# A change to a kernel

A Trainium2 kernel in raw Bass. Each change is traced through the code before it is run; then its result is given, and at the end why.

## The inputs

From the reference program:

~~~python
D_MODEL = 1024
BATCH = 1
SEQ = 256
DEPTH = 2
GRID_W = 64
CTX_LEN = 256
HEAD_DIM = 64
MIX_WIDTH = D_MODEL
N_MIX_HEADS = MIX_WIDTH // HEAD_DIM
N_DIR = 2
RET_HEADS = N_MIX_HEADS // 4
RET_WIDTH = RET_HEADS * HEAD_DIM
RET_CHUNK = 128
GDN_HEADS = N_MIX_HEADS // 4
GDN_WIDTH = GDN_HEADS * HEAD_DIM
GDN_CHUNK = 64
GDN_CONV = 5
SWA_HEADS = N_MIX_HEADS - RET_HEADS - GDN_HEADS
SWA_KV_HEADS = SWA_HEADS // 4
SWA_GROUP = SWA_HEADS // SWA_KV_HEADS
SWA_WIDTH = SWA_HEADS * HEAD_DIM
SWA_KV_WIDTH = SWA_KV_HEADS * HEAD_DIM
WINDOW = 128
ATTN_BLOCK = 128
ROPE_BASE = 10000.0
RET_COLS = 4 * RET_WIDTH
GDN_COLS = 4 * GDN_WIDTH + 2 * N_DIR * GDN_HEADS
SWA_COLS = SWA_WIDTH + 2 * SWA_KV_WIDTH
IN_COLS = RET_COLS + GDN_COLS + SWA_COLS
DENSE_FF = 2816
N_EXPERTS = 8
TOP_K = 2
EXPERT_FF = 3584
MOE_BLOCK = 128
N_DENSE_LAYERS = (DEPTH + 1) // 2
N_MOE_LAYERS = DEPTH // 2
EPS = 1e-6
kernel_name = 'hybrid_retention_deltanet_swa_moe_dit'
~~~

The reference program's inputs, by name, type and shape:

~~~text
x: float32 [1, 256, 1024]
c: float32 [1, 1024]
ctx: float32 [1, 256, 1024]
c_ctx: float32 [1024]
ada_w: float32 [2, 1024, 6144]
ada_b: float32 [2, 6144]
norm1_g: float32 [2, 1024]
w_in: float32 [2, 1024, 2832]
ret_decay: float32 [2, 2, 4]
ret_gn_g: float32 [2, 256]
gdn_conv_w: float32 [2, 5, 768]
gdn_a_log: float32 [2, 2, 4]
gdn_dt_bias: float32 [2, 2, 4]
gdn_norm_g: float32 [2, 64]
swa_sink: float32 [2, 8]
w_out: float32 [2, 1024, 1024]
norm2_g: float32 [2, 1024]
ffn_w1: float32 [1, 1024, 2816]
ffn_w3: float32 [1, 1024, 2816]
ffn_w2: float32 [1, 2816, 1024]
router_w: float32 [1, 1024, 8]
moe_w1: float32 [1, 8, 1024, 3584]
moe_w3: float32 [1, 8, 1024, 3584]
moe_w2: float32 [1, 8, 3584, 1024]
final_g: float32 [1024]
~~~

## The kernel

This version passes the check below. Parts that the changes do not touch are left out, as marked.

~~~python
from contextlib import ExitStack
import numpy as np
import concourse.bass as bass
from concourse import mybir
F32 = mybir.dt.float32
I32 = mybir.dt.int32
ALU = mybir.AluOpType
ACT = mybir.ActivationFunctionType
AX_X = mybir.AxisListType.X
P = 128
D = 1024
DT = D // P
# ... lines 13 to 19 left out
CHUNK = 64
# ... lines 21 to 23 left out
EFF = 3584
EC = EFF // 512
# ... lines 26 to 37 stand in the diff
    _at += _n
NCONST = _at
NEARLY = CONST["head_mean"][0]
# ... lines 41 to 45 left out
def const_table():
    t = np.zeros((P, NCONST), np.float32)
    def put(name, a):
        o, n = CONST[name]
        t[:, o:o + n] = np.asarray(a, np.float32).reshape(P, n)
    r = np.arange(P)
    row, col = r[:, None], r[None, :]
    same = row // CHUNK == col // CHUNK
    put("ident", np.eye(P))
    put("ones", np.ones((P, P)))
# ... lines 56 to 63 stand in the diff
    put("before", row < col)
    put("iota", np.broadcast_to(col, (P, P)))
    lv = [(col // b == row // b + 1) & ((col // b) % 2 == 1) for b in LEVELS]
    put("level0", np.stack(lv, 1))
    put("level1", np.stack([m.T for m in lv], 1))
    j = np.arange(256).reshape(2, P).T[:, :, None]
    i = np.arange(256)[None, None, :]
    put("diff", i - j)
    put("diag2", 1.0 + (i == j))
    put("band", np.where(np.abs(i - j) <= 128, 0.0, NEG))
    n = np.arange(LAT, dtype=np.float32)
    inv = np.float32(10000.0) ** (-np.arange(16, dtype=np.float32) / np.float32(16))
    f = r % 32
    ang = np.where(f[:, None] < 16, (n // 64)[None, :], (n % 64)[None, :]).astype(np.float32) * inv[f % 16][:, None]
    put("cos", np.cos(ang))
# ... lines 79 to 84 stand in the diff
class Ledger:
    def __init__(self, nc, ctx, known):
# ... lines 87 to 92 left out
    def mark(self, name, key, n=1):
        self.count[name] = self.count.get(name, 0) + n
        assert (name, key) not in self.at, (name, key)
# ... lines 96 to 101 left out
    def note(self, name, key, value):
        assert (name, key) not in self.at, (name, key)
# ... lines 104 to 106 left out
def build(nc, A, out, ctab, known):
    ctx = ExitStack()
    with ctx:
        L = Ledger(nc, ctx, known)
        mark, when = L.mark, L.when
        def sb(name, n, dt=F32):
            return ctx.enter_context(nc.sbuf_tensor(name, [P, n], dt))
        ring = sb("ring", NSLOT * SLOT)
        xT = sb("xT", DT * TOK)[:, :].rearrange("p (k n) -> p k n", k=DT)
        hbuf = sb("hT", DT * TOK)
        hT = hbuf[:, :].rearrange("p (k n) -> p k n", k=DT)
        oT = hT
        table = sb("table", NCONST)
        work = sb("work", 6192)
        gates = sb("gates", 2048)
# ... lines 122 to 132 stand in the diff
            o, n = CONST[name]
            return table[:, o:o + n] if i is None else table[:, o + i * P:o + (i + 1) * P]
        ident = const("ident")
        eps = const("eps")
# ... lines 137 to 155 left out
        assert carve.at <= 5 * SLOT
# ... lines 157 to 159 left out
        assert carve.at == 5 * SLOT
# ... lines 161 to 167 left out
        def smk(h, part):
            return grp(smask, 3 * (h % 2) + part)
# ... lines 170 to 191 left out
        sm_at = [0]
        def sml(n):
            sm_at[0] += n
            return small[:, sm_at[0] - n:sm_at[0]]
        ab = sml(64)
        spz, spe, spl = sml(32), sml(32), sml(32)
        gl = sml(32)
# ... lines 199 to 204 left out
        ssq = sml(32)
        mx, nmx, rsm, es, den = (sml(4) for _ in range(5))
# ... lines 207 to 213 stand in the diff
        def rts(n):
            rt_at[0] += n
# ... lines 216 to 221 left out
        itemf = small[:, 352:424]
        items = itemf[:, :].rearrange("p (i u t) -> p i u t", i=3, u=12)
        poolone = sb("poolone", 1)
# ... lines 225 to 228 left out
        condv = cond[:, :].rearrange("p (k n) -> p k n", k=DT)
        loads = []
        where = {}
        def load(key, s, pieces):
            loads.append((key, s, pieces))
            where[key] = s
        def wtile(ap, c0, n):
            return ap[:, c0:c0 + n].rearrange("(k p) n -> p k n", p=P)
        def kslot(s, n=512):
            return slot(s)[:, 0:DT * n].rearrange("p (k n) -> p k n", k=DT)
        def load_ada(l, n, s):
            load(("ada", l, n), s, [(kslot(s), wtile(A["ada_w"][l], n * 512, 512))])
        for l in range(2):
# ... lines 242 to 245 left out
            for n, (name, c0) in enumerate((("gqk", 1024), ("gvz", 1536), ("kvab", None), ("sq", 2064),
                                            ("rqk", 0), ("rvg", 512))):
                v = kslot(n % 3)
# ... lines 249 to 253 left out
            if l == 0:
                for i, (la, n) in enumerate([(0, n) for n in range(4, 12)] + [(1, n) for n in range(12)]):
                    load_ada(la, n, i % 2)
            for n in range(2):
                load(("wo", l, n), n, [(kslot(n), wtile(A["w_out"][l], n * 512, 512))])
# ... lines 259 to 305 left out
        def bank(key):
            return psum[L.noted("bank", key, 0)]
        def full(key):
            return when(f"bank_full{L.noted('bank', key, 0)}", key)
        def read(key):
            assert key not in was_read, key
            was_read.add(key)
            return L.sem(f"bank_read{L.noted('bank', key, 0)}"), 1
        def drained(key):
            return L.sem(f"bank_read{L.noted('bank', key, 0)}"), L.noted("turn", key, 1)
# ... lines 316 to 329 left out
        def _(sp):
# ... lines 331 to 353 left out
            def expert(item, e):
# ... lines 355 to 357 left out
                for n, (kind, c) in enumerate(STREAM):
# ... lines 359 to 368 left out
                    else:
                        dst = kslot(s)
                        src = (w1e if kind == "w1" else w3e)[:, :, c * 512:(c + 1) * 512]
                    sp.dma_start(dst, src).then_inc(moe_slot_full[s], 16)
            with sp.Fori(0, EXPERTS) as e:
                expert(e, e)
            sp.wait_ge(ints_ready, 1)
            n_over = sp.value_load(ints[0:1, 0:1], min_val=0, max_val=3)
            with sp.Fori(0, ITEMS - EXPERTS) as o:
                with sp.If(o < n_over):
                    e = sp.value_load(ints[0:1, bass.ds(o + 1, 1)], min_val=0, max_val=EXPERTS - 1)
                    expert(o + EXPERTS, e)
# ... lines 381 to 385 left out
        def _(pe):
# ... lines 387 to 392 left out
            def mm(o, w, x, start=True, stop=True):
                return nc.tensor.matmul(o, w, x, start=start, stop=stop)
            def turn(o, x, n=P):
                return nc.tensor.transpose(o, x, ident[0:n, 0:n])
            def turn_vectors(l):
                pe.wait_ge(*when(f"vec_in{l}", l))
                o = product(("vec", l))
                turn(o[:, 0:NVEC], vrows[0:NVEC, l * P:(l + 1) * P], NVEC).then_inc(*filled(("vec", l)))
            pe.wait_ge(*when("early_in", 0))
            turn_vectors(0)
# ... lines 403 to 419 stand in the diff
                        else:
                            ins.then_inc(*filled(key))
                            fill_frees(("ada", l, n), key)
            def ada_turn(l, g):
# ... lines 424 to 430 stand in the diff
                o = product(("ss", n))
                for t in range(lo // P, TT):
# ... lines 433 to 439 stand in the diff
                    ins = mm(o[:, t * P:(t + 1) * P], rstd[:, t:t + 1].to_broadcast([P, P]), ident)
                ins.then_inc(*filled(("rstd", n)))
            def by_channel(key, w, c, x, lo=0, n=None, ks=range(DT), banks=range(8)):
                o = product(key, banks)
                for k in ks:
                    if n is not None:
                        pe.wait_ge(*when("mod", (n, k)))
                    ins = mm(o[:, lo:TOK], w[:, k, c * P:(c + 1) * P], x[:, k, lo:TOK], k == ks[0], k == ks[-1])
                ins.then_inc(*filled(key))
            def by_token(key, w, c0, n, t):
                o = product(key)
                for k in range(DT):
                    ins = mm(o[:, 0:n], hT[:, k, t * P:(t + 1) * P], w[:, k, c0:c0 + n], k == 0, k == DT - 1)
                ins.then_inc(*filled(key))
            def project(l):
                for name in ("gqk", "gvz", "kvab", "sq", "rqk", "rvg"):
# ... lines 456 to 458 left out
                    w = kslot(where[name, l])
# ... lines 460 to 483 left out
            def window(l):
                q0 = 0 if l == 0 else 2
                units = [(h, t) for h in range(8) for t in range(q0, TT)]
                def score(h, t):
# ... lines 488 to 495 left out
                    mm(o[:, 0:nk], sq[p * HD:p * HD + HD, m, t * P:(t + 1) * P], skd[p * HD:p * HD + HD, m // 2, 0:nk]
                       ).then_inc(*filled(("sc", l, h, t)))
                def turn_probs(h, t):
# ... lines 499 to 501 left out
                    for k in range(2 if t < 2 else 4):
                        ins = turn(o[:, k * P:(k + 1) * P], prob(i, 512)[:, k * P:(k + 1) * P])
                    ins.then_inc(*filled(("pt", l, h, t)))
                def values(h, t):
# ... lines 506 to 510 left out
                    o = psum[6 + m % 2]
                    pe.wait_ge(*drained(("pt", l, h, t)))
                    nk = 2 if t < 2 else 4
                    for k in range(nk):
                        ins = mm(o[p * HD:p * HD + HD, t * P:(t + 1) * P], sv[:, k, (h // 4) * HD:(h // 4) * HD + HD],
                                 pT[:, (i % 2) * 512 + k * P:(i % 2) * 512 + (k + 1) * P], k == 0, k == nk - 1)
                    if (p, t) == (1, TT - 1):
                        ins.then_inc(*filled(key))
# ... lines 519 to 526 stand in the diff
                        values(*units[i - 4])
            def retention(l):
# ... lines 529 to 533 left out
                def scores(h):
                    i, p = divmod(h, 2)
                    hp = slice(p * HD, p * HD + HD)
                    for part in range(parts):
                        key = ("rs", l, h, part)
                        o = product(key, range(6))
                        qs = slice(0, CTX) if part == 2 else slice(CTX, TOK)
                        for j in range(2):
                            kt = j if part != 1 else 2 + j
                            ins = mm(o[:, j * 256:(j + 1) * 256], rqk[hp, 2 + i, kt * P:(kt + 1) * P], rqk[hp, i, qs])
                        ins.then_inc(*filled(key))
                def values(h):
# ... lines 546 to 549 left out
                    o = psum[6 + i]
                    for part in range(parts):
                        pe.wait_ge(*drained(("rs", l, h, part)))
                    hp = slice(p * HD, p * HD + HD)
                    hv = slice(h * HD, h * HD + HD)
                    for j in range(2 if l == 0 else 0):
                        mm(o[hp, 0:CTX], rv[:, j, hv], smk(h, 2)[:, j * 256:(j + 1) * 256], j == 0, j == 1)
                    for j in range(4):
                        ins = mm(o[hp, CTX:TOK], rv[:, j, hv], smk(h, j // 2)[:, (j % 2) * 256:(j % 2 + 1) * 256],
# ... lines 559 to 563 left out
                pe.wait_ge(*when("log_decay", l))
                key = ("gsum", l)
# ... lines 566 to 592 stand in the diff
            def delta_prepare(l):
                for c in range(6):
                    pe.wait_ge(*when("conv_silu", (l, c)))
                for t in range(TT):
                    for part, cs in enumerate((range(4), range(4, 6))):
                        key = ("ct", l, t, part)
                        o = product(key)
                        for j, c in enumerate(cs):
# ... lines 601 to 607 stand in the diff
                    o = product(key)
                    for j in range(4):
# ... lines 610 to 619 stand in the diff
                at = 3 * (n % 2) + part
                if at == 0:
# ... lines 622 to 629 left out
                w = kslot(where["wo", l, m // 4])
                for k in ks[at:at + 1 + part]:
                    ins = mm(psum[L.at["bank", ("woe", l, m)]][:, CTX:TOK], w[:, k, (m % 4) * P:(m % 4 + 1) * P],
# ... lines 633 to 635 left out
            def delta(l, d):
                R6 = range(6)
                for t in range(TT):
# ... lines 639 to 641 left out
                    for j in range(4):
                        ins = turn(o[:, j * P:(j + 1) * P], kbuf(t)[:, j * P:(j + 1) * P])
# ... lines 644 to 646 left out
                    for h in range(4):
                        at = 16 * d + 4 * t + h
                        ins = mm(o[:, h * P:(h + 1) * P], gl[:, at:at + 1].to_broadcast([P, P]), const(f"incl{d}"))
# ... lines 650 to 656 stand in the diff
                        o = product(key, R6)
                        hp = slice(p * HD, p * HD + HD)
                        ts = slice(t * P, (t + 1) * P)
                        for i in range(2):
                            ins = mm(o[:, i * P:(i + 1) * P], qkT[hp, 2 + i, ts], grp(gKQ, t)[hp, i * P:(i + 1) * P])
                            if l and t < 2:
                                continue
# ... lines 664 to 670 stand in the diff
                    o = product(key, R6)
                    for h in range(4):
                        ins = turn(o[:, h * P:(h + 1) * P], grp(gTT, t)[:, h * P:(h + 1) * P])
                    ins.then_inc(*filled(key))
                def by_head(key, a, b, t):
                    o = product(key, R6)
                    for h in range(4):
                        hs = slice(h * P, (h + 1) * P)
                        ins = mm(o[:, hs], grp(a, t)[:, hs], grp(b, t)[:, hs])
# ... lines 680 to 695 left out
                for t in range(TT):
# ... lines 697 to 700 left out
                    for h in range(4):
                        i, p = divmod(h, 2)
                        th = grp(gTT, t)[:, h * P:(h + 1) * P]
                        hs = slice(h * HD, h * HD + HD)
# ... lines 705 to 710 stand in the diff
                    key = ("vn", l, d, n)
                    if (l, d, n) == (0, 1, 4):
                        ada_turn(1, 1)
# ... lines 714 to 717 left out
                    for i in range(2):
                        ins = mm(o[cs, i * P:(i + 1) * P], grp(gWU, t)[:, i * P + c * CHUNK:i * P + (c + 1) * CHUNK],
# ... lines 720 to 727 left out
                    for i in range(2 if shown else 0):
                        mm(psum[6 + i][:, cs], state[:, i, :],
                           grp(gKQ, t)[:, (2 + i) * P + c * CHUNK:(2 + i) * P + (c + 1) * CHUNK], True, False)
# ... lines 731 to 734 left out
                    for h in range(4):
                        i, p = divmod(h, 2)
                        hs = slice(h * HD, h * HD + HD)
                        ins = mm(o[p * HD:p * HD + HD, i * HD:(i + 1) * HD], grp(gKD, t, 256)[cs, hs], vnew[cs, hs])
                    ins.then_inc(*filled(key))
                    for h in range(4 if shown else 0):
                        i, p = divmod(h, 2)
                        ins = mm(psum[6 + i][p * HD:p * HD + HD, cs], vnew[:, h * HD:h * HD + HD],
                                 grp(gAtt, t)[:, h * P + c * CHUNK:h * P + (c + 1) * CHUNK], False, True)
# ... lines 744 to 746 left out
            def delta_finish(l):
                for i in range(2):
                    pe.wait_ge(*when("head_square", ("g", l, i)))
                    mm(product(("gvar", l, i), range(6))[:, needed(l):TOK], const("head_mean"), tmpB[:, needed(l):TOK])\
# ... lines 751 to 764 left out
            def out_project(l, lo):
                pe.wait_ge(*when("mixed", l))
                for n in range(2):
                    pe.wait_ge(*weights(("wo", l, n)))
                    for c in range(4):
                        m = 4 * n + c
                        if l == 0 and m < EARLY:
                            for k in (2, 3):
                                ins = mm(psum[L.at["bank", ("wo", 0, m)]][:, :], kslot(where["wo", 0, 0])[:, k, m * P:(m + 1) * P], oT[:, k, :], False, k == 3)
                            ins.then_inc(*filled(("wo", 0, m)))
                            continue
                        by_channel(("wo", l, 4 * n + c), kslot(where["wo", l, n]), c, oT, lo,
# ... lines 777 to 779 left out
            def ffn():
                for half, (f0, f1) in enumerate(FF_PARTS):
                    for f in range(f0, f1):
                        w = kslot(where["up", f - f % 2])
# ... lines 784 to 788 left out
                    for d in range(DT):
                        open_bank(pe, ("fy", half, d), d)
                    for f in range(f0, f1, 4):
# ... lines 792 to 796 left out
                        w = slot(where["down", f])[:, 0:m * D].rearrange("p (q n) -> p q n", q=m)
                        for d in range(DT):
                            for q in range(m):
                                ins = mm(psum[d][:, :], w[:, q, d * P:(d + 1) * P], hidT(f + q - f0),
                                         f == f0 and q == 0, last and q == m - 1)
                            if last:
                                ins.then_inc(*filled(("fy", half, d)))
                        if last:
                            fill_frees(("down", f), ("fy", half, DT - 1))
# ... lines 806 to 812 left out
                pe.wait_ge(phase_done, 4 * k)
            def full_here(key):
# ... lines 815 to 830 stand in the diff
                ada_bank[0] = None
                project(l)
                if l == 0:
                    ada_bank[0] = 5
                window(l)
                retention(l)
# ... lines 837 to 846 stand in the diff
                delta(l, 1)
# ... lines 848 to 854 stand in the diff
                if l == 1:
                    pe.sem_inc(moe_gate_done, EC)
# ... lines 857 to 868 left out
            for t in range(2):
                for k in range(DT):
                    ins = mm(o[:, t * 8:t * 8 + 8], hT[:, k, CTX + t * P:CTX + (t + 1) * P], router[:, k, :],
                             k == 0, k == DT - 1)
            ins.then_inc(*filled(key))
            for t in range(2):
                for q in range(2):
                    key = ("row", t, q)
                    o = product(key)
                    for j in range(4):
                        ins = turn(o[:, j * P:(j + 1) * P], hT[:, 4 * q + j, CTX + t * P:CTX + (t + 1) * P])
# ... lines 880 to 883 left out
            mm(o[:, 0:8], const("before"), sel[:, 0, :])
            mm(o[:, 8:16], const("ones"), sel[:, 0, :], True, False)
            mm(o[:, 8:16], const("before"), sel[:, 1, :], False, True)
            mm(o[:, 16:24], const("ones"), sel[:, 0, :], True, False)
            mm(o[:, 16:24], const("ones"), sel[:, 1, :], False, True).then_inc(*filled(key))
            for b in range(8):
                pe.wait_ge(L.sem(f"bank_read{b}"), uses[b])
            for t in range(2):
                for q in range(2):
                    pe.wait_ge(*drained(("row", t, q)))
            def gather():
                for q in range(2):
                    for j in range(4):
                        for t in range(2):
                            ins = mm(psum[GATHER_BANK[q]][:, j * P:(j + 1) * P],
# ... lines 899 to 979 left out
            for t in range(2):
                for q in range(2):
                    key = ("out", t, q)
                    o = product(key)
                    for j in range(4):
                        ins = turn(o[:, j * P:(j + 1) * P], hT[:, 4 * q + j, CTX + t * P:CTX + (t + 1) * P])
                    ins.then_inc(*filled(key))
        @block.scalar
        def _(act):
            step, settle = stepper(act, "act_step")
            def fn(o, i, f, **kw):
                return nc.scalar.activation(o, i, f, **kw)
            act.dma_start(table[:, 0:NEARLY], ctab[:, 0:NEARLY]).then_inc(*mark("early_in", 0, 16))
            for l in range(2):
# ... lines 994 to 1009 left out
                if l == 0:
                    act.wait_ge(*drained(("vec", 0)))
                    act.wait_ge(*when("cond_zero", 0))
                    fn(condv[:, :, 6:8], VEC[0][:, V_C:V_C + 16].rearrange("p (v k) -> p k v", v=2), ACT.Silu)\
                        .then_inc(*mark("cond", 0))
                for i, src in enumerate((A["ret_decay"][l].rearrange("d h -> (d h)"),
# ... lines 1016 to 1021 left out
            for k in range(1, DT, 2):
                act.wait_ge(*full(("x", k)))
                fn(xT[:, k, :], bank(("x", k))[:, :], ACT.Copy).then_inc(*read(("x", k)))
            def ada_rows(l, g):
# ... lines 1026 to 1032 stand in the diff
                    if n == 4:
                        act.wait_ge(*when("final_residual", k))
# ... lines 1035 to 1038 left out
                fn(root[:, lo // P:TT], bank(("ss", n))[:, lo // P:TT], ACT.Sqrt, bias=eps, scale=1.0 / D)\
# ... lines 1040 to 1042 left out
                if n == 0:
                    ada_rows(0, 0)
# ... lines 1045 to 1053 left out
            def project(l):
                lo = needed(l)
                act.wait_ge(*when("pads", l))
                for c in range(6):
# ... lines 1058 to 1060 left out
                    fn(cin[:, c, s0:2, 2:258], bank(key)[:, s0 * CTX:TOK].rearrange("p (s n) -> p s n", n=CTX),
                       ACT.Copy).then_inc(*read(key))
# ... lines 1063 to 1085 left out
                fn(spl, spe, ACT.Ln, bias=table[:, CONST["ones"][0]:CONST["ones"][0] + 1])\
                    .then_inc(*mark("gate_exps", l))
            def window(l):
                units = [(h, t) for h in range(8) for t in range(0 if l == 0 else 2, TT)]
                def turned(i):
# ... lines 1091 to 1094 left out
                    fn(pT[:, (i % 2) * 512:(i % 2) * 512 + nk], bank(key)[:, 0:nk], ACT.Copy).then_inc(*read(key))
                def out_tile(m):
# ... lines 1097 to 1099 left out
                    fn(oT[:, 4 + m, lo:TOK], bank(key)[:, lo:TOK], ACT.Copy).then_inc(*read(key))
# ... lines 1101 to 1118 left out
            def retention(l):
# ... lines 1120 to 1126 stand in the diff
                    step(fn(m[:, 512:1024], m[:, 512:1024], ACT.Exp))
                    step(fn(m[:, 0:512], const("diff"), ACT.Exp, scale=lgt[:, h:h + 1], bias=l256[:, h:h + 1]))
                    fn(tmpB[:, :], const("diff"), ACT.Exp, scale=ln1[:, h:h + 1], bias=l256[:, 4 + h:5 + h])\
# ... lines 1130 to 1134 left out
                for i in range(2):
                    key = ("ro", l, i)
                    act.wait_ge(*full(key))
                    fn(oraw2[i][:, lo:TOK], bank(key)[:, lo:TOK], ACT.Copy).then_inc(*read(key))
                for i in range(2):
                    act.wait_ge(*drained(("rmean", l, i)))
                    fn(osq2[i][:, lo:TOK], oraw2[i][:, lo:TOK], ACT.Square).then_inc(*mark("head_square", ("r", l, i)))
                for i in range(2):
                    act.wait_ge(*full(("rvar", l, i)))
                    fn(odev2[i][:, lo:TOK], bank(("rvar", l, i))[:, lo:TOK], ACT.Sqrt, bias=eps)\
                        .then_inc(*read(("rvar", l, i)))
            def delta_prepare(l):
                for t in range(TT):
                    key = ("ct", l, t, 0)
                    act.wait_ge(*full(key))
                    if t >= 2:
                        act.wait_ge(*when("squares_summed", (l, t - 2)))
                    fn((tmpA, tmpB)[t % 2][:, :], bank(key)[:, :], ACT.Square).then_inc(*mark("qk_square", (l, t)))
                    fn(tok[:, t, 0:512], bank(key)[:, :], ACT.Copy).then_inc(*read(key))
                act.wait_ge(*when("squares_summed", (l, 3)))
                fn(ssq, ssq, ACT.Sqrt, bias=eps).then_inc(*mark("qk_root", l))
                for t in range(TT):
                    key = ("qkt", l, t)
                    act.wait_ge(*full(key))
                    fn(qkT[:, :, t * P:(t + 1) * P], bank(key)[:, :].rearrange("p (c n) -> p c n", c=4), ACT.Copy)\
                        .then_inc(*read(key))
            def delta(l, d):
                def copy_out(key, dst):
                    act.wait_ge(*full(key))
                    fn(dst, bank(key)[:, :], ACT.Copy).then_inc(*read(key))
                for t in range(TT):
                    copy_out(("kq", l, d, t), grp(gKQ, t))
                for t in range(TT):
                    act.wait_ge(*when("decay_masked", (l, d, t)))
# ... lines 1169 to 1174 stand in the diff
                for t in range(TT):
                    copy_out(("wu", l, d, t), grp(gWU, t))
            def delta_finish(l):
                lo = needed(l)
                for i in range(2):
# ... lines 1180 to 1186 left out
                    fn(tmpA[:, lo:TOK], bank(("gvar", l, i))[:, lo:TOK], ACT.Sqrt, bias=eps).then_inc(*read(("gvar", l, i)))
# ... lines 1188 to 1193 left out
            def phase_leave():
                step(fn(one[:, 0:1], eps, ACT.Copy))
# ... lines 1196 to 1199 left out
            for l in range(2):
                norm(2 * l)
                project(l)
                window(l)
                retention(l)
                phase_leave()
# ... lines 1206 to 1212 stand in the diff
                delta(l, 1)
                if l == 0:
                    ada_rows(1, 1)
                delta_finish(l)
                if l == 0:
                    ada_rows(1, 2)
# ... lines 1219 to 1227 left out
            fn(one[:, 0:1], eps, ACT.Copy).then_inc(*mark("route_exp", 0))
            for t in range(2):
                for q in range(2):
                    key = ("row", t, q)
                    act.wait_ge(*full(key))
                    fn(hrow[:, t, q * 512:(q + 1) * 512], bank(key)[:, :], ACT.Copy).then_inc(*read(key))
            def rows_out(q):
                fn(hg[:, 4 * q:4 * q + 4, :], psum[GATHER_BANK[q]][:, :].rearrange("p (k n) -> p k n", k=4),
                   ACT.Copy).then_inc(moe_rows_ready, 1)
            def item(u):
                def turned(c):
                    act.wait_ge(moe_turned, u * EC + (c + 2))
                    act.wait_ge(moe_down_done, u * EC + (EC if c < 2 else EC + c - 1))
                    fn(mhT[:, (c % 2) * 512:(c % 2) * 512 + 512], psum[4][:, :], ACT.Copy).then_inc(moe_hidT_ready, 1)
                for c in range(EC):
                    act.wait_ge(moe_gate_done, u * EC + (EC + c + 1))
                    act.wait_ge(moe_hid_ready, u * EC + max(c, 1))
                    fn((tmpA, tmpB)[c % 2][:, :], psum[c % 2][:, :], ACT.Silu).then_inc(moe_silu_ready, 1)
                    if c == 0:
                        act.wait_ge(moe_spread, u + 1)
                        fn(spread, psum[3][:, 0:256], ACT.Copy).then_inc(moe_spread_ready, 1)
# ... lines 1249 to 1277 left out
        def _(dve):
# ... lines 1279 to 1282 left out
            v.memset(cond[:, :], 0.0).then_inc(*mark("cond_zero", 0))
# ... lines 1284 to 1290 left out
            def ada(l, g):
                key = ("adaT", l, g)
                dve.wait_ge(*full(key))
                dve.wait_ge(*drained(("vec", l)))
                ms = slice(16 * g, 16 * g + 16)
                v.tensor_tensor(modv[l][:, ms, :].rearrange("p (j c) v -> p j c v", j=4),
                                bank(key)[:, 0:32].rearrange("p (c j v) -> p j c v", c=4, j=4),
                                VEC[l][:, ms].rearrange("p (j c) -> p j c", j=4).unsqueeze(3)
                                .broadcast_to([P, 4, 4, 2]), ALU.add).then_inc(*read(key))
                dve.wait_ge(*drained(key))
                if g != 1:
                    w = g // 2
                    m = modv[l][:, 24 * w + 8:24 * w + 16, :]
                    gain = VEC[l][:, V_N2 if w else V_N1:][:, 0:8].unsqueeze(2).broadcast_to([P, 8, 2])
                    v.scalar_tensor_tensor(out=m, in0=m, scalar=1.0, in1=gain, op0=ALU.add, op1=ALU.mult)\
                        .then_inc(*mark("scales", (l, w)))
# ... lines 1307 to 1429 left out
            def retention(l):
                def args(h):
                    m = dec(h)
                    step(v.tensor_scalar(tmpA[:, :], const("diff"), lsum[:, h:h + 1], 0.0, ALU.mult, ALU.min))
                    settle()
                    v.scalar_tensor_tensor(out=m[:, 512:1024], in0=const("diff"), scalar=ln1[:, h:h + 1],
# ... lines 1436 to 1444 left out
                for h in range(4):
                    m = dec(h)
                    dve.wait_ge(*when("decays_exp", (l, h)))
                    step(v.tensor_tensor(m[:, 512:1024], m[:, 512:1024], const("diag2"), ALU.mult))
# ... lines 1449 to 1456 left out
                    for part in range(2 if l else 3):
                        key = ("rs", l, h, part)
                        dve.wait_ge(*full(key))
                        v.scalar_tensor_tensor(out=smk(h, part), in0=bank(key)[:, :], scalar=SCALE,
# ... lines 1461 to 1468 stand in the diff
                        for p in range(2):
# ... lines 1470 to 1493 left out
            def delta_prepare(l):
# ... lines 1495 to 1508 left out
                for t in range(TT):
                    dve.wait_ge(*drained(("ct", l, t, 0)))
                    x = tok[:, t, 0:512].rearrange("p (h n) -> p h n", n=HD)
                    v.tensor_tensor(x, x, ssq[:, 8 * t:8 * t + 8].unsqueeze(2).broadcast_to([P, 8, HD]), ALU.mult)\
                        .then_inc(*mark("qk_unit", (l, t)))
            def delta(l, d):
                for t in range(TT):
# ... lines 1516 to 1518 left out
                    v.tensor_tensor(grp(gP1, t).rearrange("p (h n) -> p h n", h=4),
                                    bank(key)[:, :].rearrange("p (h n) -> p h n", h=4),
                                    gcs[:, at:at + 4].unsqueeze(2).broadcast_to([P, 4, P]), ALU.subtract)\
                        .then_inc(*read(key))
                for t in range(TT):
                    dve.wait_ge(*when("decay_ready", (l, d, t)))
                    for p in range(2):
                        key = ("kkqk", l, d, t, p)
                        dve.wait_ge(*full(key))
                        for j, dst in enumerate((gAT,) if l and t < 2 else (gAT, gAtt)):
# ... lines 1529 to 1535 left out
                for t in range(TT):
                    dve.wait_ge(*when("NT", (l, d, 0, t)))
                    v.tensor_tensor(grp(gTT, t).rearrange("p (h n) -> p h n", h=4),
                                    ident.unsqueeze(1).broadcast_to([P, 4, P]),
                                    grp(gNT, t).rearrange("p (h n) -> p h n", h=4), ALU.subtract)\
                        .then_inc(*mark("TT_first", (l, d, t)))
                for lv in range(1, 6):
                    for t in range(TT):
                        for name, dst in (("TP", gT), ("TTP", gTT)):
# ... lines 1545 to 1549 left out
                                dve.wait_ge(*(drained(("T0", l, d, t)) if name == "TP" else when("TT_first", (l, d, t))))
                            else:
# ... lines 1552 to 1557 stand in the diff
                v.memset(state[:, :, :], 0.0).then_inc(*mark("state_zero", (l, d)))
                for n, (t, c) in enumerate(steps(d)):
                    cs = slice(c * CHUNK, (c + 1) * CHUNK)
# ... lines 1561 to 1577 left out
                    if (l, d, n) == (0, 1, 4):
                        ada(1, 1)
# ... lines 1580 to 1618 left out
            def ffn():
                for half, (f0, f1) in enumerate(FF_PARTS):
# ... lines 1621 to 1625 left out
                    for k in range(DT):
                        if half:
                            dve.wait_ge(*drained(("fy", 0, k)))
                        residual(0, ("fy", half, k), k, 40, 0)
                        if half and k >= 2:
# ... lines 1631 to 1637 left out
            for l in range(2):
# ... lines 1639 to 1644 left out
                retention(l)
                phase_leave()
# ... lines 1647 to 1653 stand in the diff
                delta(l, 1)
                delta_finish(l)
                if l == 0:
                    ada(1, 2)
# ... lines 1658 to 1672 left out
            ex = const("expert")
            step(v.tensor_tensor(less, ex.unsqueeze(1).broadcast_to([P, 8, 8]),
                                 ex.unsqueeze(2).broadcast_to([P, 8, 8]), ALU.is_lt))
# ... lines 1676 to 1678 left out
            for t in range(2):
                a = lgts[:, t, :].unsqueeze(1).broadcast_to([P, 8, 8])
                b = lgts[:, t, :].unsqueeze(2).broadcast_to([P, 8, 8])
# ... lines 1682 to 1700 left out
            step(v.tensor_tensor(wexp, wexp, wsum.unsqueeze(2).broadcast_to([P, 2, 8]), ALU.mult))
# ... lines 1702 to 1715 left out
                    v.tensor_scalar(dst[:, t * P:(t + 1) * P], const("iota"), itemf[:, t:t + 1],
                                    itemf[:, 24 * i + t:24 * i + t + 1], ALU.is_equal, ALU.mult)\
# ... lines 1718 to 1756 left out
            def item(u):
                for c in range(EC):
# ... lines 1759 to 1761 left out
                    v.tensor_tensor(hid[:, (c % 2) * 512:(c % 2) * 512 + 512], (tmpA, tmpB)[c % 2][:, :],
                                    psum[2 + c % 2][:, :], ALU.mult).then_inc(moe_hid_ready, 1)
# ... lines 1764 to 1769 left out
                                v.tensor_scalar(dst[:, t * P:(t + 1) * P], const("iota"),
                                                itemf[:, bass.ds(u * 2 + (t + 2), 1)],
                                                itemf[:, bass.ds(u * 2 + (t + 2 + 24 * i), 1)],
                                                ALU.is_equal, ALU.mult).then_inc(moe_picks, 1)
# ... lines 1774 to 1776 left out
                v.tensor_copy(yrow[:, 0:512], psum[6][:, :]).then_inc(moe_y_half, 1)
                dve.wait_ge(moe_y_half, u + 1)
                v.tensor_copy(yrow[:, 512:1024], psum[7][:, :]).then_inc(moe_y_ready, 1)
# ... lines 1780 to 1914 left out
~~~

## The check

Each version is built for the chip and then run in the instruction-level simulator with its race detector on. The run must end, and the outputs must be finite and agree with the reference within bounds. A version can fail by a data race, a semaphore race, a deadlock, NaN or inf, wrong values, a read of memory that it has not written, or a refusal by the build. The simulator fills memory that was never written with NaN and refuses most reads of bytes that still belong to an earlier tile.

## Change 1, to the kernel above

~~~diff
--- before.py
+++ after.py
@@ -26,12 +26,13 @@
 ITEMS = EXPERTS + 3
 NEG = -1e30
 SLOT = 4096
+COND = 38
 NSLOT = 7
 LEVELS = (1, 2, 4, 8, 16, 32)
 CONST = {}
 _at = 0
-for _name, _n in (("ident", P), ("ones", P), ("eps", 1), ("expert", 8), ("head_mean", P), ("incl0", P), ("incl1", P), ("half0", P),
-                  ("half1", P), ("neg0", P), ("neg1", P), ("before", P), ("iota", P), ("same", P),
+for _name, _n in (("ident", P), ("ones", P), ("eps", 1), ("expert", 8), ("fold", 8), ("head_mean", P), ("incl0", P), ("incl1", P), ("half0", 1),
+                  ("half1", 1), ("neg0", P), ("neg1", P), ("before", P), ("iota", P), ("same", P),
                   ("level0", 6 * P), ("level1", 6 * P), ("diff", 512), ("diag2", 512),
                   ("band", 512), ("cos", LAT), ("sin", LAT)):
     CONST[_name] = (_at, _n)
@@ -56,8 +57,8 @@
     put("head_mean", (row // HD == col // HD) / HD)
     put("incl0", same & (row <= col))
     put("incl1", same & (row >= col))
-    put("half0", np.broadcast_to(row < CHUNK, (P, P)))
-    put("half1", np.broadcast_to(row >= CHUNK, (P, P)))
+    put("half0", row < CHUNK)
+    put("half1", row >= CHUNK)
     put("same", same)
     put("neg0", np.where(same & (col >= row), 0.0, NEG))
     put("neg1", np.where(same & (col <= row), 0.0, NEG))
@@ -79,6 +80,7 @@
     put("sin", np.sin(ang) * np.where(r % 64 < 32, -1.0, 1.0)[:, None])
     put("eps", np.full((P, 1), EPS))
     put("expert", np.broadcast_to(np.arange(8), (P, 8)))
+    put("fold", row % 32 == np.arange(8)[None, :])
     return t
 def needed(l):
     return 0 if l == 0 else CTX
@@ -122,11 +124,11 @@
         tmpA, tmpB = sb("tmpA", 512), sb("tmpB", 512)
         vecT = sb("vecT", 2 * P)
         mods = [sb(f"mods{l}", 96) for l in range(2)]
-        cond = sb("cond", DT * 14)
+        cond = sb("cond", DT * COND)
         arow = sb("arow", 512)
         one = sb("one", 1)
         rows = sb("rows", 64)
-        small = sb("small", 720)
+        small = sb("small", 600)
         ints = sb("ints", 4, I32)
         psum = [ctx.enter_context(nc.psum_tensor(f"bank{i}", [P, 512], F32)) for i in range(8)]
         def const(name, i=None):
@@ -207,7 +209,7 @@
         lgt, lsum, l256, ln1, ealog = sml(8), sml(4), sml(8), sml(4), sml(8)
         sink8 = sml(8)
         root, rstd = sml(TT), sml(TT)
-        assert sm_at[0] <= 720, sm_at
+        assert sm_at[0] <= 600, sm_at
         router = sb("router", 64)[:, :].rearrange("p (k e) -> p k e", k=DT)
         rt = small[:, 0:352]
         rt_at = [0]
@@ -403,17 +405,19 @@
             ada_at = [0]
             def ada(count):
                 for _ in range(count):
-                    l, n, k = ada_at[0] // (12 * DT), ada_at[0] // DT % 12, ada_at[0] % DT
+                    l, n, half = ada_at[0] // 24, ada_at[0] // 2 % 12, ada_at[0] % 2
                     ada_at[0] += 1
                     g, j = divmod(n, 4)
                     key = ("ada", l, g)
-                    if (j, k) == (0, 0):
+                    if (j, half) == (0, 0):
                         open_bank(pe, key, 5)
-                    if k == 0:
+                    if half == 0:
                         pe.wait_ge(*weights(("ada", l, n)))
-                    ins = mm(psum[5][0:8, :], condv[:, k, 6 - 2 * j:14 - 2 * j], kslot(where["ada", l, n])[:, k, :],
-                             (j, k) == (0, 0), (j, k) == (3, DT - 1))
-                    if k == DT - 1:
+                    for c in range(4):
+                        k = 4 * half + c
+                        ins = mm(psum[5][32 * c:32 * c + 32, :], condv[:, k, 6 - 2 * j:38 - 2 * j],
+                                 kslot(where["ada", l, n])[:, k, :], (j, half) == (0, 0), (j, half) == (3, 1))
+                    if half:
                         if j < 3:
                             ins.then_inc(*mark("ada_slot_used", (l, n)))
                             L.note("released", ("ada", l, n), ("ada_slot_used", (l, n)))
@@ -424,7 +428,7 @@
                 pe.wait_ge(*drained(("ada", l, g)))
                 o = product(("adaT", l, g), range(6))
                 for c in range(4):
-                    ins = turn(o[:, 8 * c:8 * c + 8], arow[0:8, c * P:(c + 1) * P], 8)
+                    ins = mm(o[:, 8 * c:8 * c + 8], arow[:, c * P:(c + 1) * P], const("fold"))
                 ins.then_inc(*filled(("adaT", l, g)))
             def norm(n, lo=0):
                 pe.wait_ge(*when("squares_added", (n, DT - 1)))
@@ -433,7 +437,7 @@
                     ins = mm(o[:, t:t + 1], squares(n)[:, 0, t * P:(t + 1) * P], const("ones")[:, 0:1])
                 ins.then_inc(*filled(("ss", n)))
                 if n == 0:
-                    ada(2)
+                    ada(1)
                 pe.wait_ge(*when("inverse_root", n))
                 o = product(("rstd", n))
                 for t in range(lo // P, TT):
@@ -519,8 +523,6 @@
                 for i in range(len(units) + 4):
                     if i < len(units):
                         score(*units[i])
-                    if l == 0 and i < 4 * DT:
-                        ada(1)
                     if 0 <= i - 3 < len(units):
                         turn_probs(*units[i - 3])
                     if 0 <= i - 4 < len(units):
@@ -566,27 +568,26 @@
                 o = product(key, range(6))
                 for d in range(2):
                     mm(o[:, 16 * d:16 * d + 16], const(f"incl{d}"), gl[:, 16 * d:16 * d + 16])
-                for j, name in enumerate(("same", "half0", "half1")):
-                    ins = mm(o[:, 32 + 32 * j:64 + 32 * j], const(name), gl)
+                mm(o[:, 32:64], const("same"), gl)
+                for j, name in enumerate(("half0", "half1")):
+                    ins = mm(o[:, 64 + 32 * j:96 + 32 * j], const(name).to_broadcast([P, P]), gl)
                 ins.then_inc(*filled(key))
                 for h in range(4 + 1):
                     if h < 4:
                         scores(h)
-                    if l == 0:
-                        ada(2)
-                    if h == 1 and l == 0:
-                        ada_turn(0, 1)
+                    if l == 0 and h < 4:
+                        ada(1)
                     if h >= 1:
                         values(h - 1)
                 for i in range(2):
                     if l == 0:
-                        ada(2)
+                        ada(1)
                     pe.wait_ge(*drained(("ro", l, i)))
                     mm(product(("rmean", l, i), range(6))[:, lo:TOK], const("head_mean"), oraw2[i][:, lo:TOK])\
                         .then_inc(*filled(("rmean", l, i)))
                 for i in range(2):
                     if l == 0:
-                        ada(2)
+                        ada(1)
                     pe.wait_ge(*when("head_square", ("r", l, i)))
                     mm(product(("rvar", l, i), range(6))[:, lo:TOK], const("head_mean"), osq2[i][:, lo:TOK])\
                         .then_inc(*filled(("rvar", l, i)))
@@ -601,7 +602,7 @@
                             ins = turn(o[:, j * P:(j + 1) * P], acc2[:, c, t * P:(t + 1) * P])
                         ins.then_inc(*filled(key))
                 if l == 0:
-                    ada(7)
+                    ada(2)
                 for t in range(TT):
                     key = ("qkt", l, t)
                     pe.wait_ge(*when("qk_unit", (l, t)))
@@ -610,10 +611,10 @@
                         ins = turn(o[:, j * P:(j + 1) * P], tok[:, t, j * P:(j + 1) * P])
                     ins.then_inc(*filled(key))
                 if l == 0:
-                    ada(2)
+                    ada(1)
             def between(l, d, n, part):
                 if l == 0:
-                    ada((2 if d else 3, 2)[1 - part])
+                    ada(1 if part or (d and n >= 4) else 0)
                     return
                 ks = (0, 1, 4, 5, 6, 7)
                 m = 4 * d + n // 2
@@ -650,7 +651,7 @@
                     ins.then_inc(*filled(key))
                 for t in range(TT):
                     if l == 0 and t:
-                        ada(2 if d == 0 else 4)
+                        ada(1)
                     pe.wait_ge(*drained(("kq", l, d, t)))
                     for p in range(2):
                         key = ("kkqk", l, d, t, p)
@@ -664,7 +665,7 @@
                             ins = mm(o[:, (2 + i) * P:(3 + i) * P], qkT[hp, 2 + i, ts], qkT[hp, i, ts])
                         ins.then_inc(*filled(key))
                 if l == 0:
-                    ada(2 if d == 0 else 4)
+                    ada(1)
                 for t in range(TT):
                     key = ("T0", l, d, t)
                     pe.wait_ge(*when("TT_first", (l, d, t)))
@@ -705,6 +706,8 @@
                         mm(o[p * HD:p * HD + HD, i * P:(i + 1) * P], grp(gRW, t, 256)[:, hs], th)
                         ins = mm(o[:, 256 + h * HD:256 + h * HD + HD], th, grp(gRU, t, 256)[:, hs])
                     ins.then_inc(*filled(key))
+                if (l, d) == (0, 0):
+                    ada_turn(0, 2)
                 pe.wait_ge(*when("state_zero", (l, d)))
                 for n, (t, c) in enumerate(steps(d)):
                     cs = slice(c * CHUNK, c * CHUNK + CHUNK)
@@ -815,16 +818,16 @@
                 return L.sem(f"bank_full{L.at['bank', key]}"), L.at[f"bank_full{L.at['bank', key]}", key]
             pe.wait_ge(*when("cond", 0))
             ada_bank[0] = 5
-            ada(DT)
+            ada(2)
             pe.wait_ge(*when("x_in", 3))
             for k in range(DT):
                 o = product(("x", k))
                 for t in range(TT):
                     ins = turn(o[:, t * P:(t + 1) * P], xin[:, t * D + k * P:t * D + (k + 1) * P])
                 ins.then_inc(*filled(("x", k)))
-            ada(2 * DT)
+            ada(4)
             norm(0)
-            ada(DT - 2)
+            ada(1)
             ada_turn(0, 0)
             pe.wait_ge(*when("table_in", "all"))
             for l in range(2):
@@ -837,10 +840,10 @@
                 phase_leave(("rvar", l, 1))
                 delta_prepare(l)
                 if l == 0:
-                    ada(5)
+                    ada(1)
                 phase_enter(2 * l + 1)
                 if l == 0:
-                    ada_turn(0, 2)
+                    ada_turn(0, 1)
                 delta(l, 0)
                 if l == 0:
                     ada_turn(1, 0)
@@ -848,7 +851,7 @@
                 delta_finish(l)
                 if l == 0:
                     ada_turn(1, 2)
-                    assert ada_at[0] == 24 * DT
+                    assert ada_at[0] == 48
                 phase_leave(("gvar", l, 1))
                 phase_enter(2 * l + 2)
                 ada_bank[0] = None
@@ -1026,7 +1029,7 @@
                 act.wait_ge(*full(("ada", l, g)))
                 if (l, g) != (0, 0):
                     act.wait_ge(*full(("adaT", l if g else 0, (g - 1) % 3)))
-                fn(arow[0:8, :], bank(("ada", l, g))[0:8, :], ACT.Copy).then_inc(*read(("ada", l, g)))
+                fn(arow[:, :], bank(("ada", l, g))[:, :], ACT.Copy).then_inc(*read(("ada", l, g)))
             def norm(n, lo=0):
                 l, w = divmod(n, 2)
                 for k in range(DT):
@@ -1120,7 +1123,6 @@
                 lo = needed(l)
                 if l == 0:
                     act.wait_ge(*when("table_in", "all"))
-                    ada_rows(0, 1)
                 for h in range(4):
                     act.wait_ge(*when("decay_args", (l, h)))
                     m = dec(h)
@@ -1169,6 +1171,8 @@
                     fn(grp(gP1, t), grp(gP1, t), ACT.Exp).then_inc(*mark("decay_ready", (l, d, t)))
                 for t in range(TT):
                     copy_out(("T0", l, d, t), grp(gT, t))
+                if (l, d) == (0, 0):
+                    ada_rows(0, 2)
                 for v in range(1, 6):
                     for t in range(TT):
                         copy_out(("P1", l, d, v, t), grp(gP1, t))
@@ -1206,7 +1210,7 @@
                 delta_prepare(l)
                 phase_enter(2 * l + 1)
                 if l == 0:
-                    ada_rows(0, 2)
+                    ada_rows(0, 1)
                 delta(l, 0)
                 if l == 0:
                     ada_rows(1, 0)
@@ -1461,8 +1465,6 @@
                                                in1=m[:, 0:512] if part == 0 else m[:, 512:1024],
                                                op0=ALU.mult, op1=ALU.mult).then_inc(*read(key))
                     dve.wait_ge(*drained(("rs", l, h, 1 if l else 2)))
-                    if (l, h) == (0, 0):
-                        ada(0, 1)
                     if h == 0:
                         dve.wait_ge(*when("gate_sums_exp", l))
                         step(v.tensor_tensor(bgf, beta, gex[:, 0:32], ALU.mult))
@@ -1552,6 +1554,8 @@
                                 dve.wait_ge(*drained((name, l, d, lv - 1, t)))
                             v.tensor_tensor(grp(dst, t), grp(dst, t), bank(key)[:, :], ALU.subtract)\
                                 .then_inc(*read(key))
+                if (l, d) == (0, 0):
+                    ada(0, 2)
                 if d:
                     dve.wait_ge(*drained(("su", l, 0, 7)))
                 step(v.memset(vnew, 0.0))
@@ -1647,7 +1651,7 @@
                 delta_prepare(l)
                 phase_enter(2 * l + 1)
                 if l == 0:
-                    ada(0, 2)
+                    ada(0, 1)
                 delta(l, 0)
                 if l == 0:
                     ada(1, 0)
~~~

### Trace

1. Hunks in order.
 - Constants: `COND = 38`. `fold` (8 columns) goes in before `head_mean`, and `half0`/`half1` shrink to 1 column.
 - `const_table`: the puts for `half0`, `half1` and `fold`.
 - Buffers: `cond` becomes DT*38 wide, `small` goes from 720 to 600, and its assert follows.
 - PE `ada`: a unit is now a half (4 k values), written to four 32-partition strips of `psum[5]`. `ada_turn` becomes a matmul with `fold`.
 - PE call sites: counts change in `norm`, `window`, `retention`, `delta_prepare`, `between`, `delta` and the top level. `ada_turn(0, 1)` moves behind `phase_enter(1)`, and `ada_turn(0, 2)` moves into `delta(0, 0)`. The final assert becomes 48.
 - PE `gsum`: the half columns are broadcast.
 - ACT: `ada_rows` copies 128 partitions. `ada_rows(0, 1)` leaves `retention` for the point after `phase_enter(1)`, and `ada_rows(0, 2)` goes after the T0 copies.
 - DVE: `ada(0, 1)` and `ada(0, 2)` move to match.

2. Table. The early DMA loads `table[:, 0:NEARLY]`, where NEARLY is the start of `head_mean`. `fold` sits before it, so it arrives with `early_in`, which PE waits on before any turn. `row % 32 == np.arange(8)[None, :]` has shape (128, 8), and `row < CHUNK` has shape (128, 1). Both fit `reshape(P, n)`.

3. Space. The table changes by 8 - 254 = -246 words, `cond` by +192 and `small` by -120. The net is -174 words per partition, so SBUF does not grow. The `sml` total against 600 depends on lines left out; the printed `itemf` ends at 424.

4. Are the strips legal and right? For c = 3 the output is `psum[5][96:128, :]`, the weights are 32 columns of `condv`, and K is 128. For j = 0 the slice is 6:38 and for j = 3 it is 0:32, both inside 38. The condition sits in columns 6 and 7, so it lands in rows 2j and 2j+1 of each strip, with zeros from `cond_zero` elsewhere. The Trainium skill's PSUM page says the first matmul's clear covers the bank times the quadrants written. Each strip is one quadrant, so the four starts at (0, 0) do not clear one another. Half 1 then adds k = 4 to 7, and all later j add as well. Nothing is lost.

5. Fold. `arow[:, c*P:(c+1)*P]` is the stationary operand and `fold` is [128, 8]. Output column m sums rows m, 32+m, 64+m and 96+m, which is the sum over k. ACT now writes all 128 partitions of `arow` from a bank whose four strips are all written. No NaN enters here.

6. `gsum`. `const(name).to_broadcast([P, P])` gives every stationary column the same mask over k, equal to the old matrix. `rstd[:, t:t + 1].to_broadcast([P, P])` is used the same way as a stationary operand. The values stay the same.

7. Count of `ada` units, where unit u gives n = u // 2 % 12 and half = u % 2.
 - Top level: 2, then 4, then 1 in `norm`, then 1, for a total of 8. Group (0, 0) is whole at `ada_turn(0, 0)`.
 - `retention(0)`: 4 for h = 0 to 3, 2 in the mean loop and 2 in the variance loop, total 16. Group (0, 1) is whole.
 - `delta_prepare(0)`: `ada(2)` takes units 16 and 17, and `ada(1)` takes unit 18. The top-level `ada(1)` takes unit 19, total 20.
 - `delta(0, 0)`: 3 + 1 gives 24, so group (0, 2) is whole before T0. The scan adds 8, giving 32, before `ada_turn(1, 0)`.
 - `delta(0, 1)`: 4 gives 36. n = 0 to 3 add 4, giving 40, with group (1, 1) whole by n = 4. n = 4 to 7 add 8, giving 48.
 The assert of 48 holds, and each turn finds its group complete.

8. Who frees bank 5 before each group opens? Every group begins with `open_bank(pe, key, 5)`. The only read of group (l, g) in that bank is ACT's `.then_inc(*read(("ada", l, g)))` inside `ada_rows(l, g)`. The body of `open_bank` is left out, but the bank protocol is printed: `bank_read{b}` is counted per turn, and `drained(key)` is that semaphore at the key's turn. An open must follow the read of the bank's previous turn. If it did not, the matmul would overwrite unread sums.

9. Group (0, 1), opened at unit 8 in `retention(0)`, needs `ada_rows(0, 0)`, which ACT runs in `norm(0)`. That one is met.

10. Group (0, 2) opens at unit 16. On PE, `delta_prepare(0)` issues the `ct` transposes, then `ada(2)`, and only then the loop over `("qkt", l, t)`. Unit 16 has n = 8, g = 2, j = 0 and half = 0, so it opens bank 5 and waits for the read of ("ada", 0, 1).

11. Where is that read now? The removed line `ada_rows(0, 1)` stood at the start of ACT's `retention`. The new one follows `delta_prepare(l)` and `phase_enter(2 * l + 1)`. ACT's `delta_prepare(0)` ends with `act.wait_ge(*full(("qkt", l, t)))` for t = 0 to 3. Those products come from PE after `ada(2)`.

12. The cycle: PE at unit 16 waits for ACT's copy of ("ada", 0, 1). ACT waits for ("qkt", 0, 0). PE issues that transpose behind unit 16. Could another reader release bank 5 earlier? `read` asserts `key not in was_read`, so the key has one reader, and it is the moved one. Could PE pass the transposes first? The engine page lets only weight loads move ahead, and matmuls stay in program order. The wait is also on PE's own stream.

13. Did the old schedule avoid this? Group (0, 1) ended at the window's 32 units (32 + 32 = 64 of 192). ACT read it at the start of `retention`, and group (0, 2) opened during `retention`. Its own read came after `delta_prepare`, but unit 96, which opened (1, 0), came only inside `delta(0, 0)` at t = 1. The new counts put one opening ahead of the moved read, so the old arrangement gives no cover.

14. Remaining openings. Group (1, 0) opens at unit 24 in the scan's `between` with part 1 at n = 0, and `ada_rows(0, 2)` is placed after the T0 copies, so its read does not depend on the scan. Group (1, 1) opens at unit 32 in `delta(0, 1)`, after `ada_rows(1, 0)` is queued behind `delta(0, 0)`. Both are free of a cycle. On DVE, `ada(0, 1)` still precedes the later uses of its modulation rows that are printed.

15. Weighing. The arithmetic, the strips, the fold and the table all hold. The opening of bank 5 for group (0, 2) closes a wait cycle between PE and ACT on every schedule. Only an `open_bank` without a wait would turn it into a race, and the counted turns speak against that. The forecast is a deadlock in layer 0's `delta_prepare`.

Verdict before the run: it deadlocks (chance of passing: 5 in 100).

### Result

The version deadlocked.

~~~text
DeadlockException: Deadlock detected!
simulate(): machine quiescent with 21 timeline(s) still parked — deadlock:
  core 0 I-10782: parked on SemWait { wait: SyncWait { sync_type: semaphore, id: 137, ant_name: Some("bank_full0"), wait_mode: sem_ge_imm, wait_value: Some(24), wait_reg: None }, receive_overhead_ns: 35 }
  core 0 I-1351: parked on SemWait { wait: SyncWait { sync_type: semaphore, id: 156, ant_name: Some("bank_read5"), wait_mode: sem_ge_imm, wait_value: Some(6), wait_reg: None }, receive_overhead_ns: 12 }
  core 0 I-6838: parked on SemWait { wait: SyncWait { sync_type: semaphore, id: 142, ant_name: Some("bank_full4"), wait_mode: sem_ge_imm, wait_value: Some(23), wait_reg: None }, receive_overhead_ns: 8 }
[cut]
~~~

## Trying a fix

Steps 10 to 12 found it: I-1351, parked on `bank_read5` for 6, is likely PE opening group (0, 2). `bank_full0` 24 and `bank_full4` 23 belong to other waiters; the message is cut. Only the read of ("ada", 0, 1) must move, ahead of ACT's `delta_prepare(0)`.

~~~diff
--- before.py
+++ after.py
@@ -1208,8 +1208,8 @@
                 retention(l)
                 phase_leave()
+                if l == 0:
+                    ada_rows(0, 1)
                 delta_prepare(l)
                 phase_enter(2 * l + 1)
-                if l == 0:
-                    ada_rows(0, 1)
                 delta(l, 0)
                 if l == 0:
~~~

PE finishes group (0, 1) with unit 15, before the last variance matmul of `retention(0)`, and `adaT` (0, 0) is long issued. ACT can therefore copy without any `qkt` product, and unit 16 can open bank 5. `arow` then stays untouched until `ada_turn(0, 1)`, which `ada_rows(0, 2)` awaits. Counts and space are unchanged. The remaining risk is a fault in left-out lines or in the later turns that the deadlock hid; the printed order shows none. Chance of passing: 86 in 100.

The patched version passed the check.

The run confirms that moving one read ahead of ACT's `delta_prepare(0)` clears the deadlock; the patched version was not run on a chip. The patch cures the fault. It gives up only the late place of `ada_rows(0, 1)`, so the copy now precedes ACT's `ct` work. "Only the read of ("ada", 0, 1) must move" is too strong: PE's units 16 and 17 could instead be issued after the `qkt` transposes, untested. I-1351 as PE's opening was a guess.

## Why change 1 failed

The deciding rule comes from the code: one counted read frees bank 5, and each engine meets its waits in program order, so that read may not stand behind work that PE issues after the opening. Before the change, `ada_rows(0, 1)` at the start of ACT's `retention` kept it clear of `qkt`. A chip would hang too (not run), since the Trainium skill's page on debugging hangs names unsatisfiable semaphore waits as a cause.

The trace in hindsight. The forecast was right. Steps 10 to 12 decided it, with the count in step 7 that puts unit 16 at the `ada(2)` of `delta_prepare`. Steps 8 and 15 rested on the left-out body of `open_bank`; the cure by moving only that read bears out that it does wait. The patched version keeps the strips, the fold, the broadcast masks, the counts and the other openings of step 14, so those doubts close for the simulator check. Step 3 left the `sml` total against 600 open, and the build accepting it settles that. Step 7's scan counts assumed that `between` is called with part 0 and part 1 for each n, in lines left out; the build passing the assert of 48 bears out their total. Step 14 left out one opening: group (1, 2) opens at unit 40 in the scan of `delta(0, 1)` and needs `ada_rows(1, 1)`, which follows ACT's `delta(0, 1)`. The patched version keeps that order too, and it passed.

To carry over. When work that reopens a shared PSUM bank is rescheduled on one engine, or the read that releases it is moved on another, recount at which unit each opening falls and check that the releasing read does not stand behind a wait for something the opening engine issues later.
